# A change to a kernel

A Trainium2 kernel in raw Bass. Each change is traced through the code before it is run; then its result is given, and at the end why.

## The inputs

From the reference program:

~~~python
D_MODEL = 2048
BATCH = 1
SEQ = 256
DEPTH = 1
DEC_BATCH = 8
DEC_SEQ = 1
PAST_LEN = 2048
PAGE_SIZE = 128
D_MIX = D_MODEL
D_HGRN = D_MIX // 2
HGRN_DK = 128
HGRN_DV = 128
HGRN_HEADS = D_HGRN // HGRN_DV
D_FORGET = HGRN_HEADS * HGRN_DK
D_POOL = D_MIX - D_HGRN
POOL_WINDOWS = (2, 4, 8, 16)
N_POOL = len(POOL_WINDOWS)
D_PG = D_POOL // N_POOL
POOL_BUF = max(POOL_WINDOWS) - 1
D_IN = 2 * D_FORGET + 2 * D_HGRN + D_POOL
D_FF = -(-(8 * D_MODEL) // (3 * 256)) * 256
PLE_DIM = 256
CHUNK = 16
EPS = 1e-6
kernel_name = "hymba_hgrn2_multiscale_pool_decoder"
_drawn_inputs = setup_inputs
def setup_inputs(seed: int = 0) -> dict:
    key = jax.random.key(seed)
    ks = jax.random.split(key, 20)
    f32 = jnp.float32
    def nrm(k, shape, scale):
        return jax.random.normal(k, shape, f32) * scale
    def gain(k, shape):
        return 1.0 + 0.02 * jax.random.normal(k, shape, f32)
    return {
        'x_prompt': nrm(ks[0], (BATCH, SEQ, D_MODEL), 1.0),
        'x_sample': nrm(ks[1], (DEC_BATCH, DEC_SEQ, D_MODEL), 1.0),
        'state_hgrn': nrm(ks[2], (DEPTH, DEC_BATCH, HGRN_HEADS, HGRN_DK, HGRN_DV), 0.5),
        'state_pool': nrm(ks[3], (DEPTH, DEC_BATCH, POOL_BUF, D_POOL), 1.0),
        'p_prompt': nrm(ks[4], (DEPTH, BATCH, SEQ, PLE_DIM), 1.0),
        'p_sample': nrm(ks[5], (DEPTH, DEC_BATCH, DEC_SEQ, PLE_DIM), 1.0),
        'g_mix': gain(ks[6], (DEPTH, D_MODEL)),
        'w_in': nrm(ks[7], (DEPTH, D_MODEL, D_IN), D_MODEL ** -0.5),
        'lb_logits': nrm(ks[8], (DEPTH, D_FORGET), 0.5),
        'g_head': gain(ks[9], (DEPTH, HGRN_DV)),
        'w_pool': nrm(ks[10], (DEPTH, N_POOL, D_PG, D_PG), D_PG ** -0.5),
        'pool_scale': gain(ks[11], (DEPTH, D_POOL)),
        'w_out': nrm(ks[12], (DEPTH, D_MIX, D_MODEL), D_MIX ** -0.5),
        'g_ffn': gain(ks[13], (DEPTH, D_MODEL)),
        'w_gate_up': nrm(ks[14], (DEPTH, D_MODEL, 2 * D_FF), D_MODEL ** -0.5),
        'w_down': nrm(ks[15], (DEPTH, D_FF, D_MODEL), D_FF ** -0.5),
        'w_ple': nrm(ks[16], (DEPTH, PLE_DIM, D_MODEL), PLE_DIM ** -0.5),
        'g_ple': gain(ks[17], (DEPTH, D_MODEL)),
        'w_ple_gate': nrm(ks[18], (DEPTH, D_MODEL, D_MODEL), D_MODEL ** -0.5),
        'g_final': gain(ks[19], (D_MODEL,)),
    }
def setup_inputs(seed=0):
    import zlib
    import numpy as np
    out = dict(_drawn_inputs(seed))
    spreads = {}
    factors = {'g_head': 7.106, 'pool_scale': 5.444, 'g_ffn': 4.746, 'g_ple': 7.438, 'g_final': 2.91}
    for name, (base, spread) in spreads.items():
        noise = np.random.default_rng([zlib.crc32(name.encode()), seed]).standard_normal(out[name].shape)
        drawn = base * np.exp(spread * noise) if base else spread * noise
        out[name] = __import__('jax').numpy.asarray(drawn.astype(out[name].dtype))
    for name, factor in factors.items():
        out[name] = (out[name] * factor).astype(out[name].dtype)
    return out
~~~

## The kernel

This version passes the check below. Parts that the changes do not touch are left out, as marked.

~~~python
from contextlib import ExitStack
import numpy as np
import concourse.bass as bass
from concourse import mybir
ALU = mybir.AluOpType
ACT = mybir.ActivationFunctionType
F32 = mybir.dt.float32
F16 = mybir.dt.float16
U8 = mybir.dt.uint8
P = 128
D = 2048
KT = D // P
SEQ = 256
NSAMP = 8
TOK = SEQ + NSAMP
# ... lines 16 to 24 left out
EPS = 1e-6
LEVELS = 8
COLS = 512
BLOCK_KT = 2
TPG = COLS // P
RAW_SLOTS = 4
HL_SLOTS = 8
AHEAD = 4
WSCALE = 1024.0
NSCALE = 8.0
# ... lines 35 to 41 left out
VEC_ROWS = (("g_mix", KT), ("g_ffn", KT), ("g_ple", KT), ("g_final", KT),
# ... lines 43 to 46 left out
NVEC = sum(n for _, n in VEC_ROWS)
# ... lines 48 to 95 left out
for _ in range(OUT_GROUPS - 1):
# ... lines 97 to 99 left out
for _ in range(OUT_GROUPS):
# ... lines 101 to 127 left out
FAST_PAIRS = (0, 1)
NPAIRS = len(FAST_PAIRS)
DOWN_PAIRS = (2, 4, 6, 8)
DOWN_T = ((0, 8), (8, 10), (10, 12), (12, 13), (13, 14), (14, 15), (15, 16))
T_SOON, T_LATE = (1, 3), (0, 2, 4, 5, 6)
DOWN_SUMS = 3 * len(DOWN_PAIRS)
# ... lines 134 to 140 stand in the diff
MIX_BLOCKS += [(S_POOL, 0, j) for j in range(2)]
# ... lines 142 to 148 stand in the diff
        JOBS += [(f"pt_{k}", "dve") for k in range(2)]
    for _c in range(QUADS):
        _r = _b - QUAD_AT[_c]
        if _r == 0:
            JOBS += [(f"dg_{_c}_{a}", "dve") for a in range(2)]
        elif _r in range(2, 16, 2):
            JOBS += [(f"lv_{_c}_{_r // 2 - 1}", "dve")]
        elif _r in (9, 11):
            JOBS += [(f"vt_{2 * _c + (_r - 9) // 2}", "act")]
        elif _r == 16:
            JOBS += [(f"cr_{_c}", "act")]
        elif _r in (18, 19):
            JOBS += [(f"ks_{2 * _c + _r - 18}", "act")]
        elif _r in (20, 21):
            JOBS += [(f"o_{2 * _c + _r - 20}", "act")]
        elif _r == 22:
            JOBS += [(f"sf_{_c}", "act")]
    for _p in range(PAIRS):
        _r = _b - SAMPLE_AT[_p]
        if _r == 0:
            JOBS += [(f"kv_{_p}", "act")]
        elif _r in (2, 4):
# ... lines 171 to 191 left out
JOB = {name: n for n, (name, _) in enumerate(JOBS)}
JOB_BANKS = 4
MASKS = P + 2 * (P - 2)
def job_value(name):
    return JOB[name] + 1
def drained_value(n):
    return sum(e == JOBS[n][1] for _, e in JOBS[:n + 1])
def drain_of(name):
    return JOBS[JOB[name]][1], drained_value(JOB[name])
def build(nc, io):
    with ExitStack() as ctx:
        def sb(name, shape, dt=F32):
            return ctx.enter_context(nc.sbuf_tensor(name, shape, dt))
        def sem(name):
            return ctx.enter_context(nc.semaphore(name))
        raw = sb("raw", [P, RAW_SLOTS, BLOCK_KT * COLS])
        hl = sb("hl", [P, 2, HL_SLOTS * BLOCK_KT * COLS], F16)
        hi, lo = (hl[:, n, :].rearrange("p (s c) -> p s c", s=HL_SLOTS) for n in range(2))
# ... lines 210 to 214 left out
        n_hi = nrm[:, 0:KT * TOK // 2].bitcast(F16).rearrange("p (k t) -> p k t", t=TOK)
        n_lo = nrm[:, KT * TOK // 2:].bitcast(F16).rearrange("p (k t) -> p k t", t=TOK)
# ... lines 217 to 221 left out
        h_all = hid[:, :].rearrange("p (k t) -> p k t", t=TOK)
# ... lines 223 to 270 left out
        gate_t = sb("gate_t", [P, TPG, TOK])
# ... lines 272 to 275 left out
        dt16 += [x.rearrange("p a t -> p (a t)").bitcast(F16) for x in (a32[:], tg32[:], gate_t[:, 0:2])]
# ... lines 277 to 282 left out
        win_sel = sb("win_sel", [NSAMP * POOL_BUF, 4, NSAMP])
        vec = sb("vec", [P, NVEC])
        gm8 = sb("gm8", [P, KT])
        gf8 = sb("gf8", [P, KT])
        gh8 = sb("gh8", [P, 1])
        ps8 = sb("ps8", [P, 8])
# ... lines 289 to 294 stand in the diff
        rs_o = sb("rs_o", [P, HEADS, 2])
        o_smp = sb("o_smp", [P, HEADS, NSAMP])
        o_sq = sb("o_sq", [P, HEADS, NSAMP])
        o_ms = sb("o_ms", [P, HEADS, NSAMP])
        pt_hi = sb("pt_hi", [P, 2, TOK], F16)
        pt_lo = sb("pt_lo", [P, 2, TOK], F16)
        h_sq, h_ssq = a32[:, 0, :], a32[:, 1, :]
        k_pack = a32[:].rearrange("p a t -> p (a t)")[:, 0:4 * P].rearrange("p (h t) -> p h t", h=4)
# ... lines 303 to 309 stand in the diff
        idle16 = hi[:, HL_SLOTS - 1, 0:TOK]
        acc = ctx.enter_context(nc.psum_tensor("acc", [P, TPG, 512], F32))
        wrk = ctx.enter_context(nc.psum_tensor("wrk", [P, JOB_BANKS, 512], F32))
        es_bank = JOB["es"] % JOB_BANKS
        third = [wrk[:, (es_bank + n) % JOB_BANKS, :] for n in (1, 2)]
        class Sums:
            def __init__(self, half, last=False):
                self.pair = acc[:, 2 * half:2 * half + 2, 0:TOK]
                self.a, self.b, self.c = acc[:, 2 * half, :], acc[:, 2 * half + 1, :], third[half]
# ... lines 319 to 325 left out
        landed = [sem(f"landed{s}") for s in range(RAW_SLOTS)]
        hi_done, lo_done, used = sem("hi_done"), sem("lo_done"), sem("used")
        acc_done, acc_free = sem("acc_done"), sem("acc_free")
        gate_ready = sem("gate_ready")
        job_done = sem("job_done")
        drained = {"act": sem("drained_act"), "dve": sem("drained_dve")}
        x_in = [sem("x_in0"), sem("x_in1"), sem("x_in_smp")]
        id_in, c_in, v_in, p_in, buf_in = sem("id_in"), sem("c_in"), sem("v_in"), sem("p_in"), sem("buf_in")
        state_in = [sem("state_in0"), sem("state_in1")]
        state_out = [sem("state_out0"), sem("state_out1")]
        stored, buf_stored = sem("stored"), sem("buf_stored")
        const_ready, idle_ready, xq_ready, ns_ready = sem("const_ready"), sem("idle_ready"), sem("xq_ready"), sem("ns_ready")
        xs_ready, ns_hi = sem("xs_ready"), sem("ns_hi")
        x_blk_in, masks_ready, x_ready = sem("x_blk_in"), sem("masks_ready"), sem("x_ready")
        sq_ready, mean_ready, rstd_ready, xn_ready = sem("sq_ready"), sem("mean_ready"), sem("rstd_ready"), sem("xn_ready")
        n_hi_ready, n_ready, n_odd = sem("n_hi_ready"), sem("n_ready"), sem("n_odd")
        q16_ready, s_hi_ready, s_lo_ready = sem("q16_ready"), sem("s_hi_ready"), sem("s_lo_ready")
        lev_ready, tot_ready, zero_ready = sem("lev_ready"), sem("tot_ready"), sem("zero_ready")
        sf_out = sem("sf_out")
        pool_ready, pd_hi_ready, pd_ready = sem("pool_ready"), sem("pd_hi_ready"), sem("pd_ready")
        mix_tmp, mix_hi, mix_ready = sem("mix_tmp"), sem("mix_hi"), sem("mix_ready")
        chain = sem("chain")
        esum_ready, hsq_ready, diag_ready = sem("esum_ready"), sem("hsq_ready"), sem("diag_ready")
        out_chain, ffn_chain, down_chain, gate_chain = (sem(n) for n in ("out_chain", "ffn_chain", "down_chain", "gate_chain"))
        e_rstd, e_ready, osq_ready, kv4_ready, xn_bc, rs_final = sem("e_rstd"), sem("e_ready"), sem("osq_ready"), sem("kv4_ready"), sem("xn_bc"), sem("rs_final")
# ... lines 351 to 356 stand in the diff
        down_sums, down_p1, h_ready, nh_ready = (sem(n) for n in ("down_sums", "down_p1", "h_ready", "nh_ready"))
        half_done = sem("half_done")
        named = {"used": used, "acc_done": acc_done}
        def ntmp(k):
            return (a32, tg32)[k % 4 // 2][:, k % 2, :]
        def y_bank(eng, name):
            eng.wait_ge(job_done, job_value(name))
            return wrk[:, JOB[name] % JOB_BANKS, :]
        def y_cols(c):
            return slice(Y_GROUPS[c][0] * P, (Y_GROUPS[c][-1] + 1) * P)
        def late_bank(n, cols):
            return n if cols is LATE_COLS else n - LATE_TILES[0]
# ... lines 369 to 378 left out
        def _(sp):
            def load(st, i, j, src, first=False):
                if not first:
                    sp.wait_ge(lo_done, st.block(i, j) - st.raw_before(i, j) + 1)
# ... lines 383 to 400 left out
            sp.dma_start(x_tok[:, 0, :], io["x_prompt"][0, 0:P, :]).then_inc(x_in[0], 16)
            sp.dma_start(x_tok[:, 1, :], io["x_prompt"][0, P:SEQ, :]).then_inc(x_in[1], 16)
# ... lines 403 to 434 left out
            sp.wait_ge(drained["act"], drain_of("yp_3_1")[1])
            sp.dma_start(io["y_prompt"][0, P:SEQ, Y_EARLY:], y_tok[:, 1, Y_EARLY:]).then_inc(stored, 16)
            sp.wait_ge(drained["act"], drain_of("yq")[1])
            sp.dma_start(io["y_sample"].rearrange("b o (k d) -> (b o k) d", d=P), y_smp).then_inc(stored, 16)
            for n, cols in enumerate((slice(0, Y_CUT), slice(Y_CUT, Y_LATE))):
                sp.wait_ge(y_scaled, 3 + n)
                sp.dma_start(io["y_prompt"][0, 0:P, cols], y_tok[:, 0, cols]).then_inc(stored, 16)
# ... lines 442 to 447 left out
        def _(pool):
            def load_state(h):
                pool.dma_start(state[:, h % 2, :, :], io["state_hgrn"][0, :, h, :, :].rearrange("b d v -> d b v"))\
                    .then_inc(state_in[h % 2], 16)
            for name, n in VEC_ROWS:
                at = VEC_AT[name][0]
# ... lines 454 to 460 stand in the diff
            pool.dma_start(ple_smp, io["p_sample"][0, :, 0, :]).then_inc(p_in, 16)
            pool.wait_ge(drained["dve"], drain_of(f"n1_{KT - 1}")[1])
            nc.gpsimd.memset(scores[:, 0:2], 0.0)
            nc.gpsimd.memset(kv_wide[0], 0.0)
            for n in range(2):
# ... lines 466 to 468 left out
            def x_blocks(ns):
                for n in ns:
                    m, q = n // 4, n % 4
                    pool.wait_ge(lo_done, X_LOAD_AT + AHEAD + 2 * n // 3)
                    src = io["x_prompt"][0, 32 * m:32 * m + 32, :].rearrange("r (k q f) -> r k q f", q=4, f=32)
                    pool.dma_start(x_blk[32 * q:32 * q + 32, :, 32 * m:32 * m + 32], src[:, :, q, :]).then_inc(x_blk_in, 16)
            for h in range(2):
                pool.wait_ge(lo_done, STATE_LOAD_AT[h] + AHEAD)
# ... lines 477 to 480 left out
            for p in range(PAIRS):
                for h in (2 * p, 2 * p + 1):
                    pool.wait_ge(drained["dve"], drain_of(f"ou_{p}_3")[1])
# ... lines 484 to 492 left out
                if p == 1:
                    pool.wait_ge(job_done, job_value("sb"))
# ... lines 495 to 497 left out
            pool.wait_ge(drained["act"], drain_of("ut_1")[1])
            pool.dma_start(io["new_pool_prompt"][0, 0, :, :], u_last[0:POOL_BUF, :]).then_inc(buf_stored, 16)
            pool.dma_start(io["new_pool_sample"][0, :, POOL_BUF - 1, :], u_last[POOL_BUF:, :]).then_inc(buf_stored, 16)
            for k in range(1, KT, 2):
                pool.wait_ge(n_hi_ready, KT + k + 1)
                pool.wait_ge(xn_ready, X_SCALED + k + 1)
                nc.gpsimd.tensor_tensor(n_lo[:, k, :], ntmp(k), n_hi[:, k, :], ALU.subtract).then_inc(n_odd, 1)
        @block.scalar
        def _(act):
            def split(st, i, j, half=0):
                act.wait_ge(landed[st.raw_slot(j)], 16 * st.landed(i, j))
                b = st.block(i, j)
                if not (isinstance(b, int) and b < HL_SLOTS):
                    act.wait_ge(used, b - st.hl_before(i, j) + 1)
                nc.scalar.activation(hi[:, st.hl_slot(j, half), :], raw[:, st.raw_slot(j), :], ACT.Copy,
                                     scale=WSCALE).then_inc(hi_done, 1)
            def gates(st, i, ns, c, j=0, reuse=False):
                for n in ns:
# ... lines 516 to 518 left out
                    if st is S_IN and IN_KIND[i] == "f":
# ... lines 520 to 522 left out
                        nc.scalar.activation(smp, acc[:, n, SEQ:TOK], ACT.Sigmoid, scale=c).then_inc(gate_ready, 1)
                        continue
                    nc.scalar.activation(gate_t[:, n, :], acc[:, n, 0:TOK], ACT.Sigmoid, scale=c).then_inc(gate_ready, 1)
            def group(st, i, evac, nxt=None, between=None, done=AHEAD, late=0):
# ... lines 527 to 530 left out
                if nxt is None:
# ... lines 532 to 539 left out
            def wait_job(name):
                act.wait_ge(job_done, job_value(name))
            act.dma_start(ident[:], io["c_ident"]).then_inc(id_in, 16)
            act.dma_start(x_smp, io["x_sample"][:, 0, :]).then_inc(x_in[2], 16)
            act.wait_ge(const_ready, 1)
            nc.scalar.activation(rs[:], ss[:], ACT.Sqrt)
            for a in range(2):
                act.wait_ge(x_in[a], 16)
                if a:
# ... lines 549 to 573 stand in the diff
                nc.scalar.activation(n_hi[:, k, 0:SEQ], wrk[:, JOB[f"n1_{k}"] % JOB_BANKS, 0:SEQ], ACT.Copy,
                                     scale=gm8[:, k:k + 1]).then_inc(n_hi_ready, 1)
            def evict_in(i):
                if i in IN_GATED:
                    if i in (3, 6):
                        act.wait_ge(acc_free, TPG * i)
# ... lines 580 to 582 left out
                for n in range(TPG):
                    wait_tile(act, S_IN, i, n)
                    if IN_KIND[i] == "v":
                        head, tail, smp = pieces(v_all[:, TPG * IN_HALF[i] + n, :])
                        nc.scalar.activation(head, acc[:, n, 0:P], ACT.Copy, scale=C_N)
                        nc.scalar.activation(backwards(tail), acc[:, n, P:SEQ], ACT.Copy, scale=C_N)
                        nc.scalar.activation(smp, acc[:, n, SEQ:TOK], ACT.Copy, scale=C_N).then_inc(acc_free, 1)
                        continue
                    nc.scalar.activation(dst[:, TPG * IN_HALF[i] + n, :], acc[:, n, 0:TOK], ACT.Copy, scale=C_N)\
                        .then_inc(acc_free, 1)
            def pack_keys(c, l):
                if l == 0:
                    act.wait_ge(acc_free, TPG * (3 * c + 2))
                    if c:
                        wait_job(f"lv_{c - 1}_{LEVELS - 2}")
                        act.wait_ge(drained["act"], drain_of(f"o_{2 * c - 1}")[1])
                else:
                    act.wait_ge(lev_ready, 16 * c + 2 * l + 1)
                    wait_job(f"lv_{c}_{l - 1}")
# ... lines 602 to 606 left out
            def quad_part(c, r):
                if r in range(0, 14, 2):
                    pack_keys(c, r // 2)
                if r in (9, 11):
                    name = f"vt_{2 * c + (r - 9) // 2}"
                    wait_job(name)
                    nc.scalar.activation(v_tok[:, r - 9:r - 7], wrk[:, JOB[name] % JOB_BANKS, :]
                                         .rearrange("p (h a v) -> p h a v", h=2, a=2), ACT.Copy).then_inc(drained["act"], 1)
                elif r == 16:
                    wait_job(f"cr_{c}")
                    nc.scalar.activation(scores[:, 2], wrk[:, JOB[f"cr_{c}"] % JOB_BANKS, :]
                                         .rearrange("p (h t) -> p h t", h=4), ACT.Copy).then_inc(drained["act"], 1)
                elif r in (18, 19):
                    name = f"ks_{2 * c + r - 18}"
                    wait_job(name)
                    nc.scalar.activation(k_end_tok[:, 2 * r - 36:2 * r - 34], wrk[:, JOB[name] % JOB_BANKS, :]
                                         .rearrange("p (h a v) -> p h a v", h=2, a=2), ACT.Copy).then_inc(drained["act"], 1)
                elif r in (20, 21):
                    p = 2 * c + r - 20
                    wait_job(f"o_{p}")
                    if p:
                        act.wait_ge(drained["act"], drain_of(f"o_{p - 1}")[1])
# ... lines 629 to 633 left out
                    nc.scalar.activation(o_tok[:, 2 * p:2 * p + 2], o_ps, ACT.Copy).then_inc(drained["act"], 1)
                elif r == 22:
# ... lines 636 to 638 left out
                    nc.scalar.activation(s_final[:], wrk[:, JOB[f"sf_{c}"] % JOB_BANKS, :]
                                         .rearrange("p (h v) -> p h v", h=4), ACT.Copy).then_inc(drained["act"], 1)
                    act.wait_ge(drained["act"], drain_of(f"sf_{c}")[1])
# ... lines 642 to 798 left out
            act.wait_ge(mean_ready, 6)
            nc.scalar.activation(rs[:, 1:3], rs[:, 1:3], ACT.Sqrt).then_inc(rstd_ready, 1)
# ... lines 801 to 804 left out
            nc.scalar.activation(y_smp, y_bank(act, "yq")[:, 0:P], ACT.Copy, scale=rs[:, 2:3]).then_inc(drained["act"], 1)
            late_sigmoid(3, LAST_COLS, 4)
            act.wait_ge(mean_ready, 7)
            nc.scalar.activation(rs[:, 0:1], rs[:, 0:1], ACT.Sqrt).then_inc(rstd_ready, 1)
# ... lines 809 to 811 left out
            act.wait_ge(drained["act"], drain_of("yp_3_0")[1])
            act.dma_start(io["y_prompt"][0, 0:P, Y_LATE:], y_tok[:, 0, Y_LATE:]).then_inc(stored, 16)
        @block.vector
        def _(dve):
            links = [0]
            stt, ts, tt = nc.vector.scalar_tensor_tensor, nc.vector.tensor_scalar, nc.vector.tensor_tensor
            def link(ins):
                if isinstance(ins, str):
                    dve.wait_ge(drained["dve"], drain_of(ins)[1])
                    return
                links[0] += 1
                ins.then_inc(chain, 1)
                dve.wait_ge(chain, links[0])
            def split(st, i, j, half=0):
                dve.wait_ge(hi_done, st.block(i, j) + 1)
                stt(lo[:, st.hl_slot(j, half), :], raw[:, st.raw_slot(j), :], WSCALE, hi[:, st.hl_slot(j, half), :],
                    ALU.mult, ALU.subtract).then_inc(lo_done, 1)
# ... lines 829 to 839 left out
            def wait_job(name):
                dve.wait_ge(job_done, job_value(name))
            def newton(r, v, tmp):
                link(stt(tmp, r, -0.5, r, ALU.mult, ALU.mult))
                link(tt(tmp, tmp, v, ALU.mult))
                return stt(r, tmp, 1.5, r, ALU.add, ALU.mult)
            def token_rstd(name, n):
                ts(ss[:, 0:2], bank(name)[:, 0:2], 1.0 / D, EPS, ALU.mult, ALU.add)
                link(drain(ts(ss[0:NSAMP, 2:3], bank(name)[0:NSAMP, 2:3], 1.0 / D, EPS, ALU.mult, ALU.add), name))
                nc.vector.reciprocal(rs[:], ss[:]).then_inc(mean_ready, 1)
                dve.wait_ge(rstd_ready, n)
                return newton(rs[:], ss[:], rt[:, 0:3])
            def rstd_row(name, n):
                link(drain(ts(h_sq, bank(name)[:, 0:TOK], 1.0 / D, EPS, ALU.mult, ALU.add), name))
                nc.vector.reciprocal(rstd_bc, h_sq).then_inc(mean_ready, 1)
                dve.wait_ge(rstd_ready, n)
                return newton(rstd_bc, h_sq, tg32[:, 0, :])
            def drain(ins, name):
                ins.then_inc(drained["dve"], 1)
                return name
            def bank(name):
                return wrk[:, JOB[name] % JOB_BANKS, :]
# ... lines 862 to 867 stand in the diff
                dve.wait_ge(x_in[a], 16)
                x = x_tok[:, a, HALF_D:]
                link(nc.vector.tensor_tensor_reduce(junk[:, HALF_D:], x, x, 1.0, 0.0, ALU.mult, ALU.add, sq_dve[:, a:a + 1]))
            half_squares(0)
            wait_job("xs")
            x_s = h_all[:, :, SEQ:TOK]
            link(drain(nc.vector.tensor_copy(x_s, bank("xs")[:, 0:KT * NSAMP].rearrange("p (k b) -> p k b", b=NSAMP)), "xs"))
# ... lines 875 to 917 stand in the diff
                drain(stt(n_lo[:, k, 0:SEQ], bank(f"n1_{k}")[:, 0:SEQ], gm8[:, k:k + 1], n_hi[:, k, 0:SEQ],
                          ALU.mult, ALU.subtract), f"n1_{k}")
            def constants():
                dve.wait_ge(rstd_ready, 2)
                dve.wait_ge(c_in, 32)
# ... lines 923 to 930 left out
                link(last)
                nc.vector.tensor_copy(masks[:, P:], masks_f[:, P:]).then_inc(masks_ready, 1)
                link(nc.vector.reciprocal(lbt[:, 2, :], lbt[:, 1, :]))
                link(tt(lbt[:, 2, :], lbt[:, 1, :], lbt[:, 2, :], ALU.mult))
                link(tt(lbt[:, 0, :], lbt[:, 2, :], lbt[:, 2, :], ALU.subtract))
                link(ts(lbt[:, 3, :], lbt[:, 0, :], -1.0, 1.0, ALU.mult, ALU.add))
                link(ts(nomlb[:], lbt[:, 3, :], -1.0, None, ALU.mult))
            def ple_tokens():
                for k in range(2):
                    wait_job(f"pt_{k}")
                    link(ts(pt_hi[:, k, :], bank(f"pt_{k}")[:, 0:TOK], NSCALE, None, ALU.mult))
                    drain(stt(pt_lo[:, k, :], bank(f"pt_{k}")[:, 0:TOK], NSCALE, pt_hi[:, k, :],
# ... lines 943 to 947 left out
            def evict_in(i):
# ... lines 949 to 951 left out
                for n in range(TPG):
# ... lines 953 to 963 left out
                    else:
                        stt(sg_all[:, k, :], acc[:, n, 0:TOK], C_N, gate_t[:, n, :], ALU.mult, ALU.mult).then_inc(acc_free, 1)
            def halves(x, l):
                return x.rearrange("p h (n s k) -> p h n s k", s=2, k=1 << l)
            def level(c, l):
                hs, size = slice(4 * c, 4 * c + 4), 1 << l
                q, k, f = (halves(x[:, hs, 0:SEQ], l) for x in (q_all, k_all, f_all))
                wait_job(f"lv_{c}_{l}" if l < LEVELS - 1 else f"cr_{c}")
                dve.wait_ge(tot_ready, 7 * c + l)
                if l == LEVELS - 1:
                    shape = [P, 4, 1, size]
                    tt(k[:, :, :, 0], k[:, :, :, 0], f[:, :, :, 1, 0:1].to_broadcast(shape), ALU.mult).then_inc(lev_ready, 1)
# ... lines 976 to 1158 left out
                    drain(nc.vector.tensor_copy(sb_sum[:].rearrange("p k b -> p (k b)"), bank("sb")[:, 0:64]), "sb")
# ... lines 1160 to 1481 left out
            def gained(i, ns=range(TPG)):
                for n in ns:
                    dve.wait_ge(gate_chain, (i * TPG + n) * 3 + 2)
                    h = tile_of(h_all, i, n)[:, 0:SEQ]
                    ts(h, h, one(g_fin, i, n), None, ALU.mult).then_inc(hg_ready, 1)
# ... lines 1487 to 1491 left out
            def y_taken(c):
                n = len(Y_GROUPS[c]) * P
                drain(nc.vector.tensor_copy(y_tok[:, 0, y_cols(c)], y_bank(dve, f"yp_{c}_0")[:, 0:n]), f"yp_{c}_0")
            def late_tile(n, cols, sig, at, summed):
# ... lines 1496 to 1503 left out
                if summed:
                    dve.wait_ge(tail_chain, at + 3)
                    tt(h_ssq[:, cols], h_ssq[:, cols], sq, ALU.add).then_inc(tail_chain, 1)
            def late_gain(n, toks):
                h = tile_of(h_all, last_gate, n)[:, toks]
                ts(h, h, one(g_fin, last_gate, n), None, ALU.mult).then_inc(hg_part, 1)
            def late_rstd(name, at, n, cols, value):
                v, r = ss[:, cols], rs[:, cols]
                wait_job(name)
                link(drain(ts(v, bank(name)[:, 0:n], 1.0 / D, EPS, ALU.mult, ALU.add), name))
                nc.vector.reciprocal(r, v).then_inc(mean_ready, 1)
                dve.wait_ge(rstd_ready, at)
                newton(r, v, rt[:, 0:n]).then_inc(rs_final, 1)
                dve.wait_ge(rs_final, value)
            def scaled(a, cols):
                ts(y_tok[:, a, cols], y_tok[:, a, cols], rs[:, a:a + 1], None, ALU.mult).then_inc(y_scaled, 1)
# ... lines 1520 to 1535 left out
            both = [x[:, SEQ:TOK].unsqueeze(2).to_broadcast([P, NSAMP, KT]) for x in (h_ssq, h_sq)]
            tt(smp_sums.rearrange("p (b k) -> p b k", k=KT), both[0], both[1], ALU.add).then_inc(tail_chain, 1)
            late_gain(2, slice(P, SEQ))
            dve.wait_ge(tail_chain, 6)
            late_gain(3, slice(P, SEQ))
            tt(h_smp.rearrange("p (b k) -> p b k", k=KT), h_all[:, :, SEQ:TOK].rearrange("p k b -> p b k"),
               g_fin.unsqueeze(1).to_broadcast([P, NSAMP, KT]), ALU.mult).then_inc(hg_part, 1)
            late_rstd("ya", 7, 2, slice(1, 3), 1)
            dve.wait_ge(drained["act"], drain_of("yp_2_1")[1])
            scaled(1, slice(0, Y_EARLY))
            scaled(1, slice(Y_EARLY, Y_LATE))
# ... lines 1547 to 1549 left out
            late_gain(3, LAST_COLS)
            late_rstd("yb", 8, 1, slice(0, 1), 2)
            dve.wait_ge(drained["dve"], drain_of("yp_2_0")[1])
            scaled(0, slice(0, Y_CUT))
            scaled(0, slice(Y_CUT, Y_LATE))
        @block.tensor
# ... lines 1556 to 1571 stand in the diff
                for j in range(blocks or st.bpg):
                    pe.wait_ge(lo_done, st.block(i, j) + 1)
                    if ready:
                        ready(j)
                    small = woven(j) if woven else iter(())
                    narrow = st.one_tile(i)
                    if st is S_IN and j == 0 and i == 0:
                        first_block(small)
                        continue
                    for n in (j // 2,) if narrow else range(TPG):
                        if j == 0 or st.closed or (narrow and j % 2 == 0):
                            t = st.tile(i, n, j)
                            if st is S_IN and IN_KIND[i - 1] == "f":
                                pe.wait_ge(gate_ready, TPG * IN_GATED.index(i - 1) + n + 1)
                            elif sigmoid_frees:
                                pe.wait_ge(gate_ready, t - (S_GATE.t0 - SIG_GATE) - (TPG - 1))
                            elif not (isinstance(t, int) and t < TPG):
                                pe.wait_ge(acc_free, t - (TPG - 1))
                        out = acc[:, n, 0:TOK]
                        for kk in range(8 if narrow else BLOCK_KT):
                            at, kt = layout(j, n, kk) if layout else (kk * COLS + n * P, BLOCK_KT * j + kk)
# ... lines 1593 to 1605 left out
                            if narrow:
                                if kk == 7:
                                    last.then_inc(used, 1)
                            elif kk == BLOCK_KT - 1:
                                if n == TPG - 1:
                                    last.then_inc(used, 1)
# ... lines 1612 to 1620 left out
            def job(name):
                n = JOB[name]
                if n >= JOB_BANKS:
                    pe.wait_ge(drained[JOBS[n - JOB_BANKS][1]], drained_value(n - JOB_BANKS))
                return wrk[:, n % JOB_BANKS, :]
            def idle_matmuls(n):
                for _ in range(n):
                    mm(wrk[:, JOB_BANKS - 1, 0:TOK], idle16[:, 0:P], idle16, start=True, stop=True)
# ... lines 1629 to 1631 left out
            pe.wait_ge(x_in[2], 16)
            out = job("xs")
# ... lines 1634 to 1636 left out
            last.then_inc(job_done, 1)
            idle_matmuls(IDLE_MMS[1])
            pe.wait_ge(const_ready, 1)
            pe.wait_ge(xq_ready, 1)
            mm(job("xq")[:, 0:NSAMP], ones[:], xs_ssq, start=True, stop=True).then_inc(job_done, 1)
            idle_matmuls(IDLE_MMS[2])
            pe.wait_ge(v_in, 16 * len(VEC_ROWS))
            nc.tensor.transpose(job("vec")[:, 0:NVEC], vec_rows, ident[0:NVEC, 0:NVEC]).then_inc(job_done, 1)
            idle_matmuls(IDLE_MMS[3])
            pe.wait_ge(mean_ready, 1)
            idle_matmuls(IDLE_MMS[4])
            pe.wait_ge(rs0_ready, 1)
# ... lines 1649 to 1662 stand in the diff
                if j == 0:
                    pe.wait_ge(ns_ready, 1)
# ... lines 1665 to 1671 stand in the diff
            def ple_features():
                pe.wait_ge(p_in, 32)
                outs = [job(f"pt_{k}") for k in range(2)]
                for k, out in enumerate(outs):
                    for a in range(2):
                        nc.tensor.transpose(out[:, a * P:(a + 1) * P], ple_tok[:, a, k * P:(k + 1) * P], ident[:])
                        yield
                for k, out in enumerate(outs):
                    nc.tensor.transpose(out[:, SEQ:TOK], ple_smp[:, k * P:(k + 1) * P], ident[0:NSAMP, 0:NSAMP])\
                        .then_inc(job_done, 1)
                yield
            def sample_kv(p):
                pe.wait_ge(kv4_ready, p // 2 + 1)
                out = job(f"kv_{p}").bitcast(F16)
                for n in range(8):
# ... lines 1687 to 1690 left out
                    if n == 7:
                        last.then_inc(job_done, 1)
                    yield
            def prompt_v(p):
                out = job(f"vt_{p}")
                for n in range(4):
                    last = nc.tensor.transpose(out[:, n * P:(n + 1) * P],
                                               v_all[:, 2 * p + n // 2, (n % 2) * P:(n % 2 + 1) * P], ident[:])
                    if n == 3:
                        last.then_inc(job_done, 1)
                    yield
            def outer(p, bs):
                if bs[0] == 0:
                    pe.wait_ge(drained["act"], drain_of(f"kv_{p}")[1])
                for bb in bs:
# ... lines 1706 to 1710 left out
                    last.then_inc(job_done, 1)
            def diagonal(c):
                pe.wait_ge(acc_free, TPG * (3 * c + 2))
                for a in range(2):
                    out = job(f"dg_{c}_{a}")
                    for h in range(4):
# ... lines 1717 to 1719 left out
                        if h == 3:
                            last.then_inc(job_done, 1)
                        yield
            def level_scores(c, l):
# ... lines 1724 to 1727 left out
                for h in range(4):
# ... lines 1729 to 1732 left out
                    if h == 3:
                        last.then_inc(job_done, 1)
                    yield
            def cross_scores(c):
                out = job(f"cr_{c}")
                pe.wait_ge(lev_ready, 16 * c + 15)
                for h in range(4):
                    last = mm(out[:, h * P:(h + 1) * P], k_all[:, 4 * c + h, 0:P], q_all[:, 4 * c + h, P:SEQ],
                              start=True, stop=True)
                    if h == 3:
                        last.then_inc(job_done, 1)
# ... lines 1744 to 2103 left out
~~~

## The check

Each version is built for the chip and then run in the instruction-level simulator with its race detector on. The run must end, and the outputs must be finite and agree with the reference within bounds. A version can fail by a data race, a semaphore race, a deadlock, NaN or inf, wrong values, a read of memory that it has not written, or a refusal by the build. The simulator fills memory that was never written with NaN and refuses most reads of bytes that still belong to an earlier tile.

## Change 1, to the kernel above

~~~diff
--- before.py
+++ after.py
@@ -134,7 +134,8 @@
 IDLE_MMS = (37, 9, 2, 10, 6, 3)
 HALF_D = D // 2
 EARLY_SPLITS = (2, 4, 6, 8, 10, 12, 14)
-X_SCALED = 4
+X_SCALED = 6
+X_CUTS = (0, 256, 512, 1024, 1536, 2048)
 MIX_BLOCKS = [(S_IN, b // 8, b % 8) for b in range(IN_BLOCKS)]
 MIX_BLOCKS += [(st, 0, j) for st in S_OUT_O[:-1] for j in range(4)]
 POOL_AT = len(MIX_BLOCKS)
@@ -142,7 +143,7 @@
 MIX_BLOCKS += [(st, 0, j) for st in S_OUT_O[-1:] + S_OUT_P for j in range(4)]
 MIX_END = len(MIX_BLOCKS)
 MIX_BLOCKS += [(S_PLE, 0, j) for j in range(4)]
-JOBS = [("xs", "dve"), ("xq", "dve"), ("vec", "dve")]
+JOBS = [("xs", "dve"), ("xq", "dve"), ("vec", "act")]
 JOBS += [(f"n1_{k}", "dve") for k in range(KT)]
 for _b in range(MIX_END):
     if _b == PT_AT:
@@ -289,6 +290,7 @@
         lbt = sb("lbt", [P, 4, 8])
         nomlb = sb("nomlb", [P, 8])
         ss = sb("ss", [P, 3])
+        eps_t = sb("eps_t", [P, 1])
         rs = sb("rs", [P, 3])
         rt = sb("rt", [P, HEADS * 2])
         ss_o = sb("ss_o", [P, HEADS, 2])
@@ -303,7 +305,7 @@
         rstd_bc, smp_sums = gate_t[:, TPG - 1, :], gate_t[:, 0, 0:P]
         diag, diag_smp = tg32[:, 0, 0:SEQ], tg32[0:NSAMP, 1, 0:NSAMP]
         ss10, rs10, nt10 = (gate_t[:, n, 0:2 + NSAMP] for n in range(3))
-        sq_act, sq_dve = gate_t[:, 3, 0:2], gate_t[:, 3, 8:10]
+        sq_act, sq_dve, sq_both = gate_t[:, 3, 0:2], gate_t[:, 3, 8:10], gate_t[:, 3, 16:18]
         xs_sq = mix[:, 0:KT * NSAMP].rearrange("p (k b) -> p k b", b=NSAMP)
         xs_n = mix[:, KT * NSAMP:2 * KT * NSAMP].rearrange("p (k b) -> p k b", b=NSAMP)
         xs_ssq = mix[:, 2 * KT * NSAMP:2 * KT * NSAMP + NSAMP]
@@ -351,6 +353,7 @@
         y_scaled = sem("y_scaled")
         tail_acc, tail_sig, tail_chain, hg_part = sem("tail_acc"), sem("tail_sig"), sem("tail_chain"), sem("hg_part")
         rs0_ready, xn_act, packed = sem("rs0_ready"), sem("xn_act"), sem("packed")
+        sq_sum, gm_ready, xs_gain = sem("sq_sum"), sem("gm_ready"), sem("xs_gain")
         ff_ready, hg_ready, xn_o = sem("ff_ready"), sem("hg_ready"), sem("xn_o")
         t_ready, sum_ready, p1_ready, up_chain, ff_hi_ready = (
             sem(n) for n in ("t_ready", "sum_ready", "p1_ready", "up_chain", "ff_hi_ready"))
@@ -454,7 +457,16 @@
                 src = io[name].rearrange("a (k p) -> (a k) p", p=P) if name != "g_final" else \
                     io[name].rearrange("(k p) -> k p", p=P)
                 pool.dma_start(vec_rows[at:at + n, :], src).then_inc(v_in, 16)
-            pool.wait_ge(x_in[1], 16)
+            pool.wait_ge(gm_ready, 1)
+            pool.wait_ge(drained["dve"], drain_of("xs")[1])
+            x_s = h_all[:, :, SEQ:TOK]
+            nc.gpsimd.tensor_tensor(xs_n, x_s, gm8[:].unsqueeze(2).to_broadcast([P, KT, NSAMP]), ALU.mult).then_inc(xs_gain, 1)
+            pool.wait_ge(xs_gain, 1)
+            pool.wait_ge(rs0_ready, 1)
+            nc.gpsimd.tensor_tensor(xs_n, xs_n, rs10[:, 2:].unsqueeze(1).to_broadcast([P, KT, NSAMP]), ALU.mult)\
+                .then_inc(xs_ready, 1)
+            pool.wait_ge(ns_hi, 1)
+            nc.gpsimd.tensor_tensor(n_lo[:, :, SEQ:TOK], xs_n, n_hi[:, :, SEQ:TOK], ALU.subtract).then_inc(ns_ready, 1)
             pool.dma_start(rcnt[:], io["c_rcnt"]).then_inc(c_in, 16)
             pool.dma_start(win_sel[:], io["c_win"]).then_inc(c_in, 16)
             pool.dma_start(ple_tok, io["p_prompt"][0, 0].rearrange("(a p) d -> p a d", p=P)).then_inc(p_in, 16)
@@ -549,25 +561,30 @@
                     act.wait_ge(sq_ready, a)
                 nc.scalar.activation(junk[:, 0:HALF_D], x_tok[:, a, 0:HALF_D], ACT.Square, accum_out=sq_act[:, a:a + 1])\
                     .then_inc(sq_ready, 1)
+            act.wait_ge(job_done, job_value("xq"))
+            nc.scalar.activation(rs10[:, 2:], wrk[:, JOB["xq"] % JOB_BANKS, 0:NSAMP], ACT.Sqrt, scale=1.0 / D, bias=eps_t[:])
+            act.wait_ge(sq_sum, 1)
+            nc.scalar.activation(rs10[:, 0:2], sq_both, ACT.Sqrt, scale=1.0 / D, bias=eps_t[:]).then_inc(rstd_ready, 1)
+            act.wait_ge(job_done, job_value("vec"))
+            vec_ps = wrk[:, JOB["vec"] % JOB_BANKS, 0:NVEC]
+            nc.scalar.activation(gm8[:], vec_ps[:, 0:KT], ACT.Copy, scale=NSCALE).then_inc(gm_ready, 1)
+            nc.scalar.activation(vec[:], vec_ps, ACT.Copy).then_inc(drained["act"], 1)
             split(S_IN, 0, 0)
-            act.wait_ge(mean_ready, 1)
-            nc.scalar.activation(rs10, rs10, ACT.Sqrt).then_inc(rstd_ready, 1)
             act.wait_ge(rs0_ready, 1)
             def x_scaled(c):
-                cols = slice(c * COLS, (c + 1) * COLS)
+                cols = slice(X_CUTS[c], X_CUTS[c + 1])
                 nc.scalar.activation(xn_tok[:, 1, cols], x_tok[:, 1, cols], ACT.Copy, scale=rs10[:, 1:2]).then_inc(xn_act, 1)
-            x_scaled(0)
             act.wait_ge(xs_ready, 1)
             nc.scalar.activation(n_hi[:, :, SEQ:TOK], xs_n, ACT.Copy).then_inc(ns_hi, 1)
-            x_scaled(1)
-            act.wait_ge(const_ready, 2)
             for k in range(KT):
+                if k == 2:
+                    x_scaled(1)
                 if k in EARLY_SPLITS:
                     split(S_IN, 0, EARLY_SPLITS.index(k) + 1)
-                if k in (2, 4):
-                    x_scaled(k // 2 + 1)
+                if k in (3, 4, 6):
+                    x_scaled((3, 4, 6).index(k) + 2)
                 if k == EXP_K:
-                    act.wait_ge(const_ready, 3)
+                    act.wait_ge(const_ready, 2)
                     nc.scalar.activation(lbt[:, 1, :], lbt[:, 0, :], ACT.Exp).then_inc(rstd_ready, 1)
                     nc.scalar.activation(gate_t[:, 3, 0:8], lbt[:, 0, :], ACT.Sigmoid)
                 wait_job(f"n1_{k}")
@@ -862,6 +879,7 @@
             nc.vector.memset(idle16, 0.0).then_inc(idle_ready, 1)
             nc.vector.memset(ones[:], 1.0)
             nc.vector.memset(ss[:], 1.0)
+            nc.vector.memset(eps_t[:], EPS)
             nc.vector.memset(ss10, 1.0).then_inc(const_ready, 1)
             dve.wait_ge(const_ready, 1)
             def half_squares(a):
@@ -875,43 +893,40 @@
             link(tt(xs_sq, x_s, x_s, ALU.mult))
             nc.vector.reduce_sum(xs_ssq, xs_sq.rearrange("p k b -> p b k"), axis=mybir.AxisListType.X).then_inc(xq_ready, 1)
             half_squares(1)
+            dve.wait_ge(sq_ready, 2)
+            tt(sq_both, sq_act, sq_dve, ALU.add).then_inc(sq_sum, 1)
+            dve.wait_ge(sq_sum, 1)
+            ts(ss10[:, 0:2], sq_both, 1.0 / D, EPS, ALU.mult, ALU.add)
             wait_job("xq")
-            drain(ts(ss10[:, 2:], bank("xq")[:, 0:NSAMP], 1.0 / D, EPS, ALU.mult, ALU.add), "xq")
-            dve.wait_ge(sq_ready, 2)
-            link(tt(ss10[:, 0:2], sq_act, sq_dve, ALU.add))
-            link(ts(ss10[:, 0:2], ss10[:, 0:2], 1.0 / D, EPS, ALU.mult, ALU.add))
-            dve.wait_ge(drained["dve"], drain_of("xq")[1])
-            nc.vector.reciprocal(rs10, ss10).then_inc(mean_ready, 1)
-            wait_job("vec")
-            drain(nc.vector.tensor_copy(vec[:], bank("vec")[:, 0:NVEC]), "vec")
-            dve.wait_ge(drained["dve"], drain_of("vec")[1])
+            link(drain(ts(ss10[:, 2:], bank("xq")[:, 0:NSAMP], 1.0 / D, EPS, ALU.mult, ALU.add), "xq"))
+            dve.wait_ge(rstd_ready, 1)
+            nc.vector.reciprocal(rs10, rs10).then_inc(mean_ready, 1)
+            dve.wait_ge(mean_ready, 1)
             def v(name):
                 at, n = VEC_AT[name]
                 return vec[:, at:at + n]
-            dve.wait_ge(rstd_ready, 1)
             newton(rs10, ss10, nt10).then_inc(rs0_ready, 1)
             dve.wait_ge(rs0_ready, 1)
             def x_scaled(a, c):
-                cols = slice(c * COLS, (c + 1) * COLS)
+                cols = slice(X_CUTS[c], X_CUTS[c + 1])
                 ts(xn_tok[:, a, cols], x_tok[:, a, cols], rs10[:, a:a + 1], None, ALU.mult).then_inc(xn_ready, 1)
             def vectors():
                 ts(gf8[:], v("g_ffn"), NSCALE, None, ALU.mult)
                 ts(gh8[:], v("g_head"), NSCALE, None, ALU.mult)
                 ts(ps8[:], v("pool_scale"), NSCALE * C_N, None, ALU.mult)
                 tt(lbt[:, 0, :], v("lb_logits"), v("lb_logits"), ALU.subtract).then_inc(const_ready, 1)
-            x_scaled(0, 0)
-            ts(gm8[:], v("g_mix"), NSCALE, None, ALU.mult).then_inc(const_ready, 1)
-            dve.wait_ge(const_ready, 2)
-            link(tt(xs_n, x_s, gm8[:].unsqueeze(2).to_broadcast([P, KT, NSAMP]), ALU.mult))
-            tt(xs_n, xs_n, rs10[:, 2:].unsqueeze(1).to_broadcast([P, KT, NSAMP]), ALU.mult).then_inc(xs_ready, 1)
+            for a in range(2):
+                x_scaled(a, 0)
             split(S_IN, 0, 0)
-            dve.wait_ge(ns_hi, 1)
-            tt(n_lo[:, :, SEQ:TOK], xs_n, n_hi[:, :, SEQ:TOK], ALU.subtract).then_inc(ns_ready, 1)
+            x_scaled(0, 1)
+            dve.wait_ge(drained["act"], drain_of("vec")[1])
             for k in range(KT):
+                if k == 2:
+                    x_scaled(0, 2)
                 if k in EARLY_SPLITS:
                     split(S_IN, 0, EARLY_SPLITS.index(k) + 1)
-                if k in (1, 3, 5):
-                    x_scaled(0, k // 2 + 1)
+                if k in (3, 5):
+                    x_scaled(0, k // 2 + 2)
                 if k == VEC_K:
                     vectors()
                 dve.wait_ge(n_hi_ready, k + 1)
@@ -1556,16 +1571,23 @@
         def _(pe):
             mm = nc.tensor.matmul
             def first_block(small):
-                for kk in range(BLOCK_KT):
-                    pe.wait_ge(drained["dve"], drain_of(f"n1_{kk}")[1])
-                    for n in range(TPG):
-                        out, cols = acc[:, n, 0:TOK], slice(kk * COLS + n * P, kk * COLS + (n + 1) * P)
-                        mm(out, hi[:, 0, cols], n_hi[:, kk, :], start=kk == 0, stop=False)
-                        mm(out, hi[:, 0, cols], n_lo[:, kk, :], start=False, stop=False)
-                        last = mm(out, lo[:, 0, cols], n_hi[:, kk, :], start=False, stop=False)
-                        if kk:
+                for w, x in ((hi, n_hi), (hi, n_lo), (lo, n_hi)):
+                    if w is lo:
+                        pe.wait_ge(lo_done, 1)
+                    for kk in range(BLOCK_KT):
+                        if x is n_lo:
+                            pe.wait_ge(drained["dve"], drain_of(f"n1_{kk}")[1])
+                        elif w is hi:
+                            pe.wait_ge(n_hi_ready, kk + 1)
+                        for n in range(TPG):
+                            cols = slice(kk * COLS + n * P, kk * COLS + (n + 1) * P)
+                            last = mm(acc[:, n, 0:TOK], w[:, 0, cols], x[:, kk, :], start=kk == 0 and x is n_hi and w is hi,
+                                      stop=False)
+                    if w is hi:
+                        for _ in range(TPG * (x is n_lo)):
                             next(small, None)
-                last.then_inc(used, 1)
+                    else:
+                        last.then_inc(used, 1)
                 for _ in small:
                     pass
             def stream(st, i, x_hi, x_lo, ready=None, layout=None, sigmoid_frees=False, woven=None, blocks=None):
@@ -1649,14 +1671,16 @@
             idle_matmuls(IDLE_MMS[5])
             def n_features(k):
                 out = job(f"n1_{k}")
-                if k % 4 == 0:
-                    pe.wait_ge(xn_ready, 1 + k // 4)
-                    pe.wait_ge(xn_act, 1 + k // 4)
+                if k * P in X_CUTS:
+                    c = X_CUTS.index(k * P)
+                    pe.wait_ge(xn_ready, 2 + c)
+                    if c:
+                        pe.wait_ge(xn_act, c)
                 nc.tensor.transpose(out[:, 0:P], xn_tok[:, 0, k * P:(k + 1) * P], ident[:])
                 yield
                 nc.tensor.transpose(out[:, P:SEQ], xn_tok[:, 1, k * P:(k + 1) * P], ident[:]).then_inc(job_done, 1)
                 yield
-            for k in range(4):
+            for k in range(2):
                 for _ in n_features(k):
                     pass
             def first_ready(j):
@@ -1665,7 +1689,7 @@
                 else:
                     pe.wait_ge(drained["dve"], drain_of(f"n1_{2 * j + 1}")[1])
             def first_jobs(j):
-                for k in (2 * j + 4, 2 * j + 5):
+                for k in (2, 3, 4, 5) if j == 0 else (2 * j + 4, 2 * j + 5):
                     if k < KT:
                         yield from n_features(k)
             stream(S_IN, 0, n_hi, n_lo, ready=first_ready, woven=first_jobs)
~~~

### Trace

1. Hunks, in order.
 - Constants: `X_SCALED` 4 to 6, new `X_CUTS`.
 - `JOBS`: `vec` (index 2, bank 2) drains on ACT.
 - SBUF: new `eps_t` [P,1]; new `sq_both` = `gate_t[:, 3, 16:18]`.
 - Semaphores: `sq_sum`, `gm_ready`, `xs_gain`.
 - Pool: takes over `xs_n` and the sample columns of `n_lo`; its wait on `x_in[1]` goes.
 - ACT: Sqrt from the `xq` bank and from `sq_both`, evicts `vec`, writes `gm8`; new `x_scaled` cuts.
 - DVE: `eps_t` memset, new rstd order, `x_scaled` for both rows of cut 0, loop placements.
 - PE: `first_block` reordered, `n_features` waits, two early features instead of four, `first_jobs`.

2. Space. `eps_t` holds 4 bytes per partition; growth is tiny and the total cannot be formed. Three more semaphores join the list.

3. Drain counts. `drained_value` is computed from `JOBS`, so `vec` gives `drained["act"]` = 1, and the DVE values behind `vec` fall by one: xs stays 1, xq 2, n1_0 is now 3. The first ACT increment is `activation(vec[:], vec_ps, ACT.Copy)`. PE's `job("n1_3")` (index 6, bank 2) waits on that value 1, so both ACT reads of bank 2 precede its transpose. The DVE drains remain xs, xq, n1_0 in order.

4. Startup arithmetic. `eps_t` is set before `memset(ss10, 1.0).then_inc(const_ready, 1)` on the strict-FIFO DVE, and ACT waits for `const_ready` 1 before its Squares. `sq_both` is written after `sq_ready` 2 and linked halves; both DVE and ACT wait for `sq_sum` 1. ACT produces sqrt(v), DVE then takes the reciprocal. Formerly it was reciprocal then Sqrt, so the value is the same up to rounding. `newton(rs10, ss10, nt10)` needs all ten of `ss10`: columns 0:2 come before the linked write of 2:10, which is waited for. The Sqrt bias is a [P,1] pointer operand, legal for ACT.

5. Does DVE see `rs10[:, 2:]`, whose ACT write carries no increment? The next ACT instruction increments `rstd_ready`, and ACT is strict FIFO; the v eviction uses the same form (head and tail without an increment, the last piece with one), though that is not the closing fact: the Trainium skill describes the ScalarE queue as strict FIFO. DVE waits for `rstd_ready` 1, then runs the reciprocal, then waits for `mean_ready` 1.

6. The `xq` bank (index 1) now has two readers: ACT's Sqrt after `job_done` for xq, and DVE's `ts(ss10[:, 2:], bank("xq")...)` after the same job. What orders them? ACT reads after its second Square. DVE reads after `sq_ready` 2, set by that Square, but nothing makes it wait for the Sqrt, nor ACT for the DVE read. They can overlap. The Trainium skill's PSUM page says two engines reading one bank and quadrant together collide on hardware. Both are reads of settled bytes, so there is no conflicting write and no value depends on their order. Whether the detector reports a read-read pair is not shown. This point stays open as a risk.

7. Can PE overwrite bank 1 before ACT's read ends? The `job` call of `n1_2` (index 5) waits only for DVE's drain of xq. Earlier, PE waits for `rs0_ready` 1, which follows `rstd_ready` 1, which follows the ACT read. Closed.

8. Vector gains. `gm8` is written by ACT and announced by `gm_ready`. Pool waits for it and for `drained["dve"]` 1 for `x_s`. ACT uses `gm8` as a scale only after `xs_ready`, which follows Pool's wait. DVE reads it after `drained["act"]` 1 and `n_hi_ready`. `vec` is read in `vectors()` after the same drain wait.

9. Pool chain. The first product increments `xs_gain`, waited for before the in-place second product. `rs0_ready` precedes the read of `rs10[:, 2:]`. `ns_hi` precedes the subtraction into `n_lo`. All operands are SBUF; GpSimd never touches PSUM here. `xs_n` lies beside `xs_sq` and `xs_ssq` in `mix`, disjoint. If the unprinted `junk` shares that region, `gm_ready` follows `sq_sum`, so both engines' squares are over. The DMAs behind the removed `x_in[1]` wait issue later than before, since `sq_sum` already implies both x loads.

10. `const_ready` is now 1 and then 2 from `vectors()`. ACT's wait at `EXP_K` is lowered to 2. A wait for 3 in an omitted line would hang; none is printed. `rstd_ready` remains 1 and 2, `mean_ready` 1 at this stage.

11. Scaling counts. DVE increments `xn_ready`: (0,0) 1, (1,0) 2, (0,1) 3, k=2 (0,2) 4, k=3 gives 3//2+2=3 5, k=5 gives cut 4 6. The total is 6 = `X_SCALED`. ACT increments `xn_act`: cut 1 at k=2, cut 2 at k=3, cut 3 at k=4, cut 4 at k=6. PE at k=0 waits 2; k=2 waits 3 and 1; k=4 waits 4 and 2; k=8 waits 5 and 3; k=12 waits 6 and 4. Each wait covers both rows of its cut.

12. Deadlock, first trip. PE needs `xn_ready` 2 for n1_0 and n1_1 (index 4 waits for xs drained). ACT splits block 0, waits for `rs0_ready` and `xs_ready`, sets `ns_hi`, enters the loop. DVE's split gets `hi_done` 1, then the `vec` drain 1, then k=0. PE's stream gets `lo_done` 1 and `ns_ready` 1. No cycle: from the other engines Pool needs only `gm_ready`, `drained["dve"]` 1, `rs0_ready`, `ns_hi`.

13. First block. The pass (hi, n_hi) waits for `n_hi_ready` 1 and 2; (hi, n_lo) waits for the DVE drains of n1_0 and n1_1; (lo, n_hi) waits for `lo_done` 1. `start` is true only for kk=0 of the first pass, one matmul per bank for n=0..3, so each bank's bits are cleared once. All three products for both kk are accumulated. `used` rises once, after the last reader.

14. Woven features. Four `next` calls emit n1_2 and n1_3. ACT reaches cut 1 after n1_1; DVE already did it. Then n1_4 (index 7) needs n1_0 drained, `xn_ready` 4 at DVE k=2, before that trip's wait, and `xn_act` 2 at ACT k=3, which needs n1_2 done, already issued. n1_5 needs n1_1 drained.

15. Middle and last trips. j=1 needs `lo_done` 2 (split at k=2) and n1_3 drained, then weaves 6, 7. j=2 weaves 8, 9: ACT's cut 3 at k=4 needs only n1_3. j=4 weaves 12, 13: cut 4 at ACT k=6 needs n1_5, at DVE k=5 needs n1_4. j=5 weaves 14, 15; j=6 gives 16, 17, stopped by `if k < KT`. Every feature 0..15 appears once, in job order.

16. `gate_t` reuse. ACT's Sigmoid into `gate_t[:, 3, 0:8]` follows `sq_sum`, so DVE's read of `sq_act` is done. Pool's read of `rs10` is finished by `xs_ready`, before ACT's loop and any gates.

17. No certain fault was found. The riskiest new access is the unordered pair of reads on the xq bank from step 6: no line orders the two, but neither writes, and the later overwrite is closed by `pe.wait_ge(rs0_ready, 1)`. A report of that bank conflict is the main way to fail; an omitted wait for `const_ready` 3 is a lesser one. The forecast is a pass.

Verdict before the run: it passes the check (chance of passing: 70 in 100).

### Result

The version failed with a data race.

~~~text
PsumBankConflict: PSUM bank conflict (core 0): DVE READ(wrk) and the earlier Activation READ(wrk) both use PSUM bank 5, partitions 0-31, and nothing orders them: the earlier instruction is Activation instruction #6 and engine DVE is only synchronized with Activation instructions through #5.
Prior Instruction I-773 : ACT Activation wait:S[job_done]>=2 out=[dt.float32@gate_t_set+266:[[1056, 128], [1, 8]]] in=[dt.float32@wrk_set+512:[[2048, 128], [1, 8]], dt.float32@eps_t_set:[[1, 128], [1, 1]], 0.00048828125, 0] func=ActivationFunctionType.Sqrt 
Current Instruction I-2330 : DVE TensorScalarPtr wait:S[job_done]>=2 out=[dt.float32@gate_t_set+2:[[1056, 128], [1, 8]]] in=[dt.float32@wrk_set+512:[[2048, 128], [1, 8]], 0.00048828125, 0.000001] op0=AluOpType.mult reverse0=False op1=AluOpType.add reverse1=False apply_transpose=False is_tensor_scalar_addr=False is_scalar_tensor_tensor=False is_tensor_tensor_scan=False negate_second_output=False  update:S[drained_dve]++1
~~~

## Trying a fix

Step 6 of the trace found this pair: I-773 is the ACT Sqrt into `rs10[:, 2:]`, Activation #6, and I-2330 is the DVE write of `ss10[:, 2:]`. Both wait only for `job_done` 2 on the bank reported as 5. DVE's knowledge ends at #5, the second Square. `rstd_ready` 1 follows the Sqrt, so its wait belongs before the DVE read.

~~~diff
--- before.py
+++ after.py
@@ -899,6 +899,6 @@
             ts(ss10[:, 0:2], sq_both, 1.0 / D, EPS, ALU.mult, ALU.add)
             wait_job("xq")
+            dve.wait_ge(rstd_ready, 1)
             link(drain(ts(ss10[:, 2:], bank("xq")[:, 0:NSAMP], 1.0 / D, EPS, ALU.mult, ALU.add), "xq"))
-            dve.wait_ge(rstd_ready, 1)
             nc.vector.reciprocal(rs10, rs10).then_inc(mean_ready, 1)
             dve.wait_ge(mean_ready, 1)
~~~

ACT increments `rstd_ready` on the Sqrt that follows the bank read, so DVE now reads bank xq after it. ACT needs only `sq_sum` and the xq job there, and DVE increments `sq_sum` earlier, so no cycle arises. No count or space changes. The first fault may have hidden another one in left-out lines, such as a memory shared with the moved Pool work or a wait on `const_ready` 3; that is the remaining risk. Chance of passing: 80 in 100.

The patched version passed the check.

The pass confirms that waiting for `rstd_ready` 1 before DVE's `xq` bank read orders the pair, and the left-out lines held no further fault that this check reports; the patched version was not run on a chip. The patch cures the fault and keeps the change. It gives up the overlap of that `ts` with ACT's two Sqrts; the `reciprocal` after it needed the same wait anyway.

## Why change 1 failed

The rule comes from the message and from the Trainium skill's PSUM page: two different engines on one bank and quadrant need an order, reads against reads included. Before the change DVE alone read the `xq` bank, and ACT took its Sqrt over `rs10` in SBUF after `mean_ready` 1.

Results on a chip could be wrong: the skill reports wrong data from such colliding reads. Whether these two short reads would meet in time was not run.

The trace in hindsight. Step 6 found the exact pair and the missing order, cited the PSUM page, then weakened it: "Both are reads of settled bytes, so there is no conflicting write and no value depends on their order." The page says the opposite: colliding readers mostly get wrong data. The step left open whether the detector reports such pairs, although the page it cited was reason enough to call the pair a fault. Step 17 repeated the error with "No certain fault was found".

Step 5 rested on ACT's FIFO order and on the v eviction, which has the same form in the version that passes. The patched version keeps that form and leans on it once more: the increment of the second Sqrt also covers the first one's read of the bank, and the check accepted it. The wait for `const_ready` 3 that step 17 feared in an omitted line did not show in the passing run either.

To carry over. When a change makes a second engine access a PSUM bank in a quadrant that another engine also uses, look for a chain of semaphores that orders the two accesses, even if both only read, because unordered accesses by two engines to one bank and quadrant conflict regardless of direction.
